# A change to a kernel

A Trainium2 kernel in raw Bass. Each change is traced through the code before it is run; then its result is given, and at the end why.

## The inputs

From the reference program:

~~~python
D_MODEL = 1024
BATCH = 1
SEQ = 256
DEPTH = 1
RET_HEADS = 4
RET_HEAD_DIM = D_MODEL // 2 // RET_HEADS
RET_WIDTH = RET_HEADS * RET_HEAD_DIM
RET_CHUNK = 128
DN_HEADS = 4
DN_HEAD_DIM = D_MODEL // 2 // DN_HEADS
DN_WIDTH = DN_HEADS * DN_HEAD_DIM
DN_CHUNK = 64
CONV_WIDTH = 4
ROPE_THETA = 10000.0
N_GROUPS = 4
EXPERTS_PER_GROUP = 8
N_EXPERTS = N_GROUPS * EXPERTS_PER_GROUP
TOP_K = 2
D_EXPERT = D_MODEL // 2
N_MOD = 6
NORM_EPS = 1e-6
IN_COLS = 4 * RET_WIDTH + 4 * DN_WIDTH + 2 * DN_HEADS
N_MIXERS = 4
EPS = 1e-6
POOL_WINDOWS = (2, 4, 8, 16)
POOL_GROUP = D_MODEL // len(POOL_WINDOWS)
S5_GROUP = 16
S5_GROUPS = D_MODEL // S5_GROUP
S5_STATE = 64
S5_DT_MIN = 1e-3
S5_DT_MAX = 1e-1
LRU_WIDTH = D_MODEL
LRU_BLOCKS = 4
LRU_BLOCK = LRU_WIDTH // LRU_BLOCKS
LRU_CONV = 4
LRU_C = 8.0
SB_HEADS = 16
SB_HEAD_DIM = D_MODEL // SB_HEADS
SB_Q_BLOCK = 128
FFN_HIDDEN = 2816
FFN_CONV = 3
_drawn_inputs = setup_inputs
def setup_inputs(seed=0):
    out = dict(first_inputs(seed))
    for name, value in second_inputs(seed + 1).items():
        if name != "x":
            out[name + "_2"] = value
    return out
def setup_inputs(seed=0):
    import zlib
    import numpy as np
    out = dict(_drawn_inputs(seed))
    spreads = {}
    factors = {'norm1_w': 3.449,
     'dn_norm_w': 4.595,
     'norm2_w': 3.37,
     'b_group': 23.52,
     'b_expert': 4.678,
     'final_norm_w': 102.77,
     'norm_mix_g_2': 74.585,
     'norm_ffn_g_2': 17.694,
     'pool_b_2': 123.33,
     'ffn_conv_b_2': 34.54}
    for name, (base, spread) in spreads.items():
        noise = np.random.default_rng([zlib.crc32(name.encode()), seed]).standard_normal(out[name].shape)
        drawn = base * np.exp(spread * noise) if base else spread * noise
        out[name] = __import__('jax').numpy.asarray(drawn.astype(out[name].dtype))
    for name, factor in factors.items():
        out[name] = (out[name] * factor).astype(out[name].dtype)
    return out
~~~

## The kernel

This version passes the check below. Parts that the changes do not touch are left out, as marked.

~~~python
from contextlib import ExitStack
import numpy as np
import concourse.bass as bass
from concourse import mybir
ALU = mybir.AluOpType
ACT = mybir.ActivationFunctionType
AX = mybir.AxisListType.X
F32 = mybir.dt.float32
F32R = mybir.dt.float32r
I32 = mybir.dt.int32
U32 = mybir.dt.uint32
R = 4
SLOTS = 64
NBLK = 256 // SLOTS
NE = 32
SPARE = 9999.0
# ... lines 17 to 22 stand in the diff
        self.sem, self.n, self.at = sem, 0, {}
    def up(self, *name):
        self.n += 1
        if name:
            self.at[name] = self.n
        return self.sem, 1
    def now(self):
        return self.sem, self.n
    def of(self, *name):
        return self.sem, self.at[name]
class Banks:
    def __init__(self):
        self.turn, self.count, self.kept, self.at = 0, [0] * 8, set(), {}
# ... lines 36 to 40 left out
    def take(self, name, keep):
        while self.turn % 8 in self.kept:
            self.turn += 1
        b = self.turn % 8
        self.turn += 1
        self.count[b] += 1
        self.at[name] = (b, self.count[b])
        if keep:
            self.kept.add(b)
        return b, self.count[b]
class Slots:
    def __init__(self):
        self.count, self.at, self.before, self.inside = {}, {}, {}, {}
    def place(self, name, s, transfers=1):
        self.count[s] = self.count.get(s, 0) + transfers
        self.before[name] = self.inside.get(s)
        self.inside[s] = name
        self.at[name] = (s, self.count[s])
class Route:
    def __init__(self, sem, p, jobs, done, bank_free, banks):
        self.p, self.jobs = p, jobs
        self.mm = done
        self.high_rows, self.low_rows, self.spread_ready = (sem(p + n) for n in ("high_rows", "low_rows", "spread_ready"))
        self.picked, self.silu_done = sem(p + "picked"), sem(p + "silu_done")
        self.bank_free, self.banks = bank_free, banks
    def drained(self, *name):
        b, k = self.banks.at[name]
        return self.bank_free[b], k
def weights_after(i):
    if i == NE - 2:
        return (NE - 1,)
    return (i + 2,) if i + 2 < NE - 1 else ()
# ... lines 73 to 120 left out
def program(nc, I, out):
    where, n_const = layout()
    ctx = ExitStack()
    with ctx:
        def sb(name, shape, dt=F32):
            return ctx.enter_context(nc.sbuf_tensor(name, shape, dt))
        def sem(name):
            return ctx.enter_context(nc.semaphore(name))
        C = sb("consts", [128, 258])
        with ExitStack() as room_v:
            vrow = room_v.enter_context(nc.sbuf_tensor("vrow", [128, 1024], F32))
        vrow_r = sb("vrow_r", [128, 1024], F32R)
        with ExitStack() as room_w:
            ring = room_w.enter_context(nc.sbuf_tensor("ring", [128, R, 4096], F32))
        ring_r = sb("ring_r", [128, R, 4096], F32R)
        X = sb("X", [128, 2, 1024])
        with ExitStack() as room_g:
            gates = room_g.enter_context(nc.sbuf_tensor("gates", [128, 2, 1024], F32))
        gates_r = sb("gates_r", [128, 2, 1024], F32R)
# ... lines 140 to 146 stand in the diff
        room_a = ctx.enter_context(ExitStack())
        def sa(name, shape):
            return room_a.enter_context(nc.sbuf_tensor(name, shape, F32))
        arena = sa("arena", [128, 3, 4096])
        proj = sa("proj", [128, 5, 2, 512])
        with ExitStack() as room_q:
            RQ = room_q.enter_context(nc.sbuf_tensor("RQ", [128, 8, 256], F32))
        RQr = room_a.enter_context(nc.sbuf_tensor("RQ_r", [128, 8, 256], F32R))
        with ExitStack() as room_h:
            hT = room_h.enter_context(nc.sbuf_tensor("hT", [128, 8, 256], F32))
        hTr = room_a.enter_context(nc.sbuf_tensor("hT_r", [128, 8, 256], F32R))
        CB = sa("consts2", [128, n_const - 258])
        part_ = sa("part", [128, 2, 512])
        stacks = sa("stacks", [128, 3, 128])
        WR = sa("WR", [128, 8, 36])
        room_a.close()
        AH, AL = (sb(k, [128, 22, 256], F32R) for k in ("act_h", "act_l"))
        WH, WL = (sb(k, [128, 2, 2048], F32R) for k in ("w_h", "w_l"))
        HH, HL = (sb(k, [128, 8, 256], F32R) for k in ("h_h", "h_l"))
        held = nc.dram_tensor("held", (128, 1024), F32, kind="Internal").ap()
        held_r = nc.dram_tensor("held_r", (128, 1280), F32, kind="Internal").ap()
        PS = [ctx.enter_context(nc.psum_tensor(f"ps{i}", [128, 512], F32)) for i in range(8)]
        def cst(name):
            a, n = where[name]
            return C[:, a:a + n] if a < 258 else CB[:, a - 258:a - 258 + n]
        s_at = [0]
# ... lines 173 to 179 stand in the diff
            n = int(np.prod(shape))
            a = w_at[0]
            w_at[0] += n
            assert w_at[0] <= 1024
# ... lines 184 to 199 left out
        def tok(n):
            return slice(n * 128, (n + 1) * 128)
        ident, incl, strict, ones = cst("ident"), cst("incl"), cst("strict"), cst("ones")
        eps, sel, half = cst("eps"), cst("sel"), cst("nhalf")
# ... lines 204 to 222 left out
        first_at = where["incl"][0] - 258
        w2_first = [CB[:, first_at:first_at + 1024], CB[:, first_at + 1024:first_at + 2048], gates[:, 1, :],
                    hT[:, 0:4, :].rearrange("p a b -> p (a b)")]
# ... lines 226 to 231 stand in the diff
        ss, rr = small(16), small(16)
        tms = [[small(8) for _ in range(3)] for _ in range(2)]
        cols, ccol = small(56), small(8)
        crep = small(256).rearrange("p (a b) -> p a b", a=8)
        modc = small(32).rearrange("p (a c) -> p a c", a=4)
        ab = small(16).rearrange("p (n h) -> p n h", n=2)
        z, az, gl, beta, ea, GC, EG, BE = (small(8).rearrange("p (n h) -> p n h", n=2) for _ in range(8))
        eal = small(4)
        angles_at = s_at[0]
        ang, kk_, cs, sn = (small(128).rearrange("p (n f) -> p n f", n=2) for _ in range(4))
        posf = small(2)
        room = small(1024)
        rt = [room[:, 256 * i:256 * i + 256].rearrange("p (h f) -> p h f", h=4) for i in range(4)]
        OR = [room[:, 512 * n:512 * n + 512].rearrange("p (h d) -> p h d", h=4) for n in range(2)]
        ab_turned = room[:, 0:256]
        AB = room[:, 256:512].rearrange("p (c n) -> p c n", c=8)
        KT = small(512).rearrange("p (h d) -> p h d", h=4)
        seg_slot = (0, 1, None, 2, 3, None)
        heads4 = "p (h d) -> p h d"
        def tap(q, c):
            return cols[:, 12 * q + c:12 * q + c + 1]
        def mixed(n, side):
# ... lines 254 to 259 stand in the diff
        L = ws(2, 36)
        lg = L[:, :, 0:4]
        gm, ohg, sc_g, m2_g = ws(2, 1), ws(2, 4), ws(2, 4), ws(2, 1)
# ... lines 263 to 265 left out
        ohg4 = ohg.unsqueeze(3).to_broadcast([128, 2, 4, 8])
        M = [ws(2, 4, 8), ws(2, 4, 8)]
        flat = [m.rearrange("p n g e -> p n (g e)") for m in M]
# ... lines 269 to 274 stand in the diff
        rows = hT[:, 5, :]
        XR = flat_p[:, 0:2048].rearrange("p (n d) -> p n d", n=2)
        XT2 = flat_p[:, 2048:3072].rearrange("p (e c s) -> p e c s", e=2, c=8)
# ... lines 278 to 294 stand in the diff
        pair_m = [small(2) for _ in range(2)]
        third = small(4).rearrange("p (n g) -> p n g", n=2)
        TH = MX[:, :, :].rearrange("p n (a t) -> p (n a) t", t=256)
        w_f = I["ffn_w_in_2"][0].rearrange("(c p) (a n) -> p c a n", p=128, a=2)
        w_o = I["ffn_w_out_2"][0].rearrange("(c p) n -> p c n", p=128)
# ... lines 300 to 304 left out
        mm, vd, ad, gd = (Tally(sem(n)) for n in ("matmuls_done", "vector_done", "scalar_done", "gpsimd_done"))
        bank_free = [sem(f"bank_free{b}") for b in range(8)]
        banks = Banks()
        slots = [ring[:, i, :] for i in range(R)] + [arena[:, i, :] for i in range(3)]
        slot_full = [sem(f"slot_full{s}") for s in range(R + 3)]
        half_full = [sem(f"half_full{s}") for s in range(R + 3)]
# ... lines 311 to 319 left out
        parts = [(kind, i, half) for kind, i in (("proj", 2), ("proj", 0), ("proj", 1), ("proj", 3), ("proj", 4))
                 for half in range(2)] + [("wo", j, half) for half in range(2) for j in range(2)]
        def part_views(s):
            kind, i, half = parts[s]
            slot, cs = units.at[kind, i][0], slice(2048 * half, 2048 * half + 2048)
            high = ring_r[:, HIGH, 2048 * (s % 2):2048 * (s % 2) + 2048]
# ... lines 326 to 332 stand in the diff
        for i, name in enumerate(moe_order):
            units.place(name, (2, 4, 5, 6, 0, 1, 3)[i % 7])
# ... lines 335 to 341 stand in the diff
        def filled(name):
            s, k = units.at[name]
            return slot_full[s], 16 * k
# ... lines 345 to 347 left out
        def drained(*name):
            b, k = banks.at[name]
            return bank_free[b], k
        (const_in, stacks_in, mods_in, consts2_in, x_in, early_in, small_in, gains_in,
         stored) = (sem(n) for n in ("const_in", "stacks_in", "mods_in", "consts2_in", "x_in", "early_in", "small_in",
                                     "gains_in", "stored"))
        ada_half = sem("ada_half")
        crep_ready, rows_ready, qk_ready, vn_ready, dn_rows, x1_ready = (
            sem(n) for n in ("crep_ready", "rows_ready", "qk_ready", "vn_ready", "dn_rows", "x1_ready"))
        chosen, places_ready, ffn_rows, split_ready, act_ready = (
            sem(n) for n in ("chosen", "places_ready", "ffn_rows", "split_ready", "act_ready"))
        silu_c, qkv_act, qk_squared, softplus_step, qk_exp, exp_decay, head_sq = (
            sem(n) for n in ("silu_c", "qkv_act", "qk_squared", "softplus_step", "qk_exp", "exp_decay", "head_sq"))
        gate_exp, second_sq, mix_rows, w_high, tap_ready, act_high = (
            sem(n) for n in ("gate_exp", "second_sq", "mix_rows", "w_high", "tap_ready", "act_high"))
        pow_ready, gate_rows, decay_ready, masked_ready, rotated, ret_rows, z_weighted, angles = (
            sem(n) for n in ("pow_ready", "gate_rows", "decay_ready", "masked_ready", "rotated", "ret_rows",
                             "z_weighted", "angles"))
        ab_zeroed, chunk_ready_a, chunk_ready_v = sem("ab_zeroed"), sem("chunk_ready_a"), sem("chunk_ready_v")
        rows_made, gated, router_scaled, h2_rows = (sem(n) for n in ("rows_made", "gated", "router_scaled", "h2_rows"))
        gains_zeroed, gains_high, gains_low = (sem(n) for n in ("gains_zeroed", "gains_high", "gains_low"))
        overflow_known, shares_ready = sem("overflow_known"), sem("shares_ready")
        split_high, split_low, rows_high, rows_low, mixed_high, gate2_in = (
            sem(n) for n in ("split_high", "split_low", "rows_high", "rows_low", "mixed_high", "gate2_in"))
        first_sq, third_sq, weighted_half, pool_scaled = (sem(n) for n in ("first_sq", "third_sq", "weighted_half", "pool_scaled"))
        main = Route(sem, "", [(e, 0) for e in range(NE)], mm, bank_free, banks)
        more = Route(sem, "more_", [(e, blk) for e in range(NE) for blk in range(1, NBLK)],
                     Tally(sem("more_matmuls_done")), [sem(f"more_bank_free{b}") for b in range(8)], Banks())
        more_full, more_used = [sem(f"more_full{i}") for i in range(3)], {}
        more_vd = Tally(sem("more_vector_done"))
        spilled, restored = sem("spilled"), sem("restored")
        more_places_ready, more_shares_ready = sem("more_places_ready"), sem("more_shares_ready")
        def tensor_program(pe):
            def take(*name, keep=False):
                b, k = banks.take(name, keep)
                if k > 1:
                    pe.wait_ge(bank_free[b], k - 1)
                return PS[b]
            def turn_over(n):
                b = banks.next()
                if banks.count[b]:
                    pe.wait_ge(bank_free[b], banks.count[b])
                for _ in range(n):
                    pe.matmul(PS[b][:, 0:256], ident, C[:, 0:256], start=True, stop=True)
# ... lines 392 to 401 left out
            def four_chunks(ps, s, n, kind, first=False, final=False):
                half = parts[s][2]
                _, high, low = part_views(s)
# ... lines 405 to 409 left out
            def ada(j, half=None):
                w = unit(("ada", j), 512)
                ps = take("ada", j)
                if half:
                    pe.wait_ge(half, 16)
# ... lines 415 to 423 left out
            def gate_total(j, src):
                ps = take("total", j)
                pe.wait_ge(*drained("ada", j))
                pe.matmul(ps[:, :], sel, src, start=True, stop=True).then_inc(*mm.up("total", j))
            def column_total(seg, half, ps=None):
                ps = ps or take("columns", seg)
                pe.wait_ge(*drained("ada", 2 * seg + half))
# ... lines 431 to 433 left out
                i.then_inc(*mm.up("columns", seg, half))
# ... lines 435 to 458 left out
            second = column_total(1, 0)
# ... lines 460 to 513 left out
            def project(s):
                _, seg, half = parts[s]
# ... lines 516 to 660 left out
            def w_out(n, j, g):
                s = parts.index(("wo", j, g))
                pe.wait_ge(mixed_high, 2 * g + n + 1)
                pe.wait_ge(split_high, s + 1)
                four_chunks(wo[n, j], s, n, 0, first=(g == 0))
                pe.wait_ge(split_low, s + 1)
                four_chunks(wo[n, j], s, n, 1)
                pe.wait_ge(*drained("m_turned", n, g))
                i = four_chunks(wo[n, j], s, n, 2, final=(g == 1))
                if g:
                    i.then_inc(*mm.up("wo", n, j))
                elif n:
                    i.then_inc(*mm.up("part", s))
# ... lines 674 to 681 left out
            for i in range(2):
                pe.wait_ge(*drained("ada", 10 + i))
                t = pe.matmul(ps[64 * i:64 * i + 64, :], sel[:, 0:64], late_part[i], start=True, stop=True)
            t.then_inc(*mm.up("gate2"))
            w_out(0, 0, 1)
            w_out(0, 1, 1)
            turn_mixed(1, 1)
            def turn_x1(n):
# ... lines 690 to 723 stand in the diff
            pe.matmul(ps[:, 32:64], ones, SM[:, 0, :], start=True, stop=False)
            pe.matmul(ps[:, 32:64], strict, SM[:, 1, :], start=False, stop=True).then_inc(*mm.up("rank"))
            ps = take("sizes")
# ... lines 727 to 749 left out
            def aside(i):
                if i == 3:
                    ps = take("fcol")
                    pe.transpose(ps[:, 0:96], stacks[0:96, 1, :], ident[0:96, 0:96])
                    pe.transpose(ps[:, 96:192], stacks[0:96, 2, :], ident[0:96, 0:96]).then_inc(*mm.up("fcol"))
# ... lines 755 to 760 left out
            def past_first():
                for b in range(8):
                    if b not in banks.kept:
                        pe.wait_ge(bank_free[b], banks.count[b])
# ... lines 765 to 768 left out
                for b in range(8):
                    if more.banks.count[b]:
                        pe.wait_ge(more.bank_free[b], more.banks.count[b])
# ... lines 772 to 780 left out
            counts = mm.n, banks.turn, list(banks.count), set(banks.kept)
            with pe.If(some < 1):
                second_half()
            mm.n, banks.turn, banks.count, banks.kept = counts
            with pe.Else():
                past_first()
                second_half()
        def expert_weights(E, kind, i):
# ... lines 789 to 794 stand in the diff
            full = (more_full[s], 16 * (i + 1))
            return ring[:, s, :].rearrange("p (a b) -> p a b", b=1024 if kind == "w2" else 512), full, full
        def tensor_experts(pe, E, acc, low, high, aside, before_first, behind_first):
            end = NE if E is main else high
            def take(*name, keep=False):
                b, k = E.banks.take(name, keep)
                if k > 1:
                    pe.wait_ge(E.bank_free[b], k - 1)
                return PS[b]
# ... lines 804 to 815 left out
            def up(i):
                u1, half1, full1 = expert_weights(E, "w1", i)
                u3, half3, full3 = expert_weights(E, "w3", i)
                ps = take("up", i)
                for k in range(8):
                    if k % 4 == 0:
                        pe.wait_ge(*E.drained("pick", i // 2, k // 4))
                        pe.wait_ge(*(half1 if k == 0 else full1))
                    pe.matmul(ps[0:SLOTS, :], XTe[i % 2][:, k, :], u1[:, k, :], start=(k == 0), stop=(k == 7))
                    if k % 4 == 0:
                        pe.wait_ge(*(half3 if k == 0 else full3))
                    t = pe.matmul(ps[64:64 + SLOTS, :], XTe[i % 2][:, k, :], u3[:, k, :], start=(k == 0), stop=(k == 7))
                    if k == 3:
                        t.then_inc(*E.mm.up("up_half", i))
                t.then_inc(*E.mm.up("up", i))
            def turn_h(i):
                ps = take("turn_h", i)
                src = HD[i % 2].rearrange("s (p c) -> s c p", c=4)
                pe.wait_ge(*E.drained("up", i))
                for c in range(4):
                    t = pe.transpose(ps[:, c * SLOTS:(c + 1) * SLOTS], src[:, c, :], ident[0:SLOTS, 0:SLOTS])
                t.then_inc(*E.mm.up("turn_h", i))
            def down(i):
                u2, half2, full2 = expert_weights(E, "w2", i)
                ps = take("down", i)
                pe.wait_ge(*E.drained("turn_h", i))
# ... lines 842 to 848 stand in the diff
                    if k == 1:
                        t.then_inc(*E.mm.up("down_half", i))
                t.then_inc(*E.mm.up("down", i))
            def combine(i):
                pe.wait_ge(E.spread_ready, i + 1)
                if E is main and i == NE - 1:
# ... lines 855 to 861 left out
            def combine_last(i):
                pe.wait_ge(*E.drained("down", i))
# ... lines 864 to 894 left out
        def tensor_last(pe, take, turn_over):
# ... lines 896 to 970 left out
            acc = [take("out", a) for a in range(4)]
# ... lines 972 to 987 left out
        def vector_program(ve):
            pow_at = [0]
            def full(*name):
                ve.wait_ge(*mm.of(*name))
                return PS[banks.at[name][0]]
            def free(*name):
                return bank_free[banks.at[name][0]], 1
# ... lines 995 to 1019 left out
                ve.tensor_tensor(modc[:, s4, :], ps[:, :, 0], b_mod[:, seg, :], ALU.add).then_inc(*free("columns", seg))
# ... lines 1021 to 1163 left out
            ve.tensor_tensor(UK, v4(ps), DEC[:, 0, :, 127:128].to_broadcast([128, 4, 128]), ALU.mult).then_inc(*free("u0"))
# ... lines 1165 to 1182 left out
            def mixed_low(n, g):
                ps = full("m_turned", n, g)
                ve.wait_ge(mixed_high, 2 * g + n + 1)
                ve.tensor_tensor(hTr[:, 4 * g:4 * g + 4, tok(n)], ps[:, :].rearrange("p (c t) -> p c t", c=4),
                                 row_high[g][:, :, tok(n)].bitcast(F32), ALU.subtract).then_inc(*free("m_turned", n, g))
# ... lines 1188 to 1200 left out
            ve.wait_ge(*drained("columns", 4))
# ... lines 1202 to 1204 left out
            ve.tensor_tensor(WRS, WR[:, :, :], modc[:, 3, :].unsqueeze(2).to_broadcast([128, 8, 36]), ALU.mult).then_inc(router_scaled, 1)
            ve.wait_ge(gate2_in, 32)
            ve.tensor_tensor(g2x, full("gate2")[:, :], bias2, ALU.add).then_inc(*free("gate2"))
            def residual(n, j):
                ps = full("wo", n, j)
                ve.wait_ge(*vd.now())
                ve.tensor_tensor(part_[:, j, :], ps[:, :], gates[:, 0, 512 * j:512 * j + 512], ALU.mult).then_inc(*free("wo", n, j))
                ve.wait_ge(*drained("wo", n, j))
                ve.tensor_tensor(X[:, n, 512 * j:512 * j + 512], X[:, n, 512 * j:512 * j + 512], part_[:, j, :],
                                 ALU.add).then_inc(*(x1_ready, 1) if j else vd.up())
# ... lines 1215 to 1220 stand in the diff
            residual(1, 0)
            copy_x1(0)
            newton(rr[:, 0:1], [q[:, 0:1] for q in tms[0]])
            vd.at["rr0",] = vd.n
# ... lines 1225 to 1232 stand in the diff
                ve.scalar_tensor_tensor(L[:, n, :], full("logits", n)[:, 0:36], rr[:, n:n + 1], rb, ALU.mult, ALU.add).then_inc(*free("logits", n))
            ve.wait_ge(*drained("logits", 0))
            ve.wait_ge(*drained("logits", 1))
            e_all = L[:, :, 4:36].rearrange("p n (g e) -> p n g e", g=4)
            rev_all = cst("rev8").unsqueeze(1).unsqueeze(1).to_broadcast([128, 2, 4, 8])
            def by_group(m):
                return m.unsqueeze(3).to_broadcast([128, 2, 4, 8])
            def before_last():
                ve.wait_ge(vd.sem, vd.n - 1)
# ... lines 1242 to 1307 left out
            def shares():
                ve.wait_ge(*mm.of("shares", 0, 3))
                ve.tensor_copy(of_block(gate_of, 0), PS[banks.at["shares", 0][0]][:, 0:NE]).then_inc(*free("shares", 0))
            def more_lists(blk):
                ve.wait_ge(*(more_vd.now() if blk > 1 else vd.now()))
                ve.tensor_scalar(slot, slot, -float(SLOTS), None, ALU.add).then_inc(*more_vd.up())
# ... lines 1314 to 1385 left out
        def vector_experts(ve, E, end, aside, places, gate_values, behind_first, middle):
            def full(*name):
                ve.wait_ge(*E.mm.of(*name))
                return PS[E.banks.at[name][0]]
            def free(*name):
                return E.bank_free[E.banks.at[name][0]], 1
            def up(i):
                ps = full("up", i)
                ve.wait_ge(E.silu_done, i + 1)
                if i > 1:
                    ve.wait_ge(*E.mm.of("turn_h", i - 2))
                ve.tensor_tensor(HD[i % 2], SL[i % 2], ps[64:64 + SLOTS, :], ALU.mult).then_inc(*free("up", i))
            def turn_h(i):
                ps = full("turn_h", i)
                if i > 1:
                    ve.wait_ge(*E.mm.of("down", i - 2))
                ve.tensor_copy(HTe[i % 2], ps[:, 0:4 * SLOTS].rearrange("p (c s) -> p c s", c=4)).then_inc(*free("turn_h", i))
            def gated_rows(i):
# ... lines 1404 to 1411 left out
                ve.scalar_tensor_tensor(YG, ps[:, :], gate_of[:, col:col + 1], g2x, ALU.mult, ALU.mult).then_inc(*free("down", i))
# ... lines 1413 to 1424 left out
            up(0)
            for i in range(end):
                before_last = E is main and i == NE - 2
# ... lines 1428 to 1436 stand in the diff
                    behind_first()
                gated_rows(i)
                if not (E is main and i in (NE - 3, NE - 1)):
# ... lines 1440 to 1452 left out
        def vector_last(ve, full, free, newton):
# ... lines 1454 to 1525 left out
            for n in range(2):
                for g in range(2):
                    ps = full("f_turned", n, g)
                    ve.wait_ge(act_high, 2 * n + g + 1)
                    ve.tensor_tensor(HL[:, 4 * g:4 * g + 4, tok(n)], ps[:, :].rearrange("p (c t) -> p c t", c=4),
                                     HH[:, 4 * g:4 * g + 4, tok(n)].bitcast(F32), ALU.subtract).then_inc(*free("f_turned", n, g))
# ... lines 1532 to 1566 left out
        def scalar_program(ac):
            def full(*name):
                ac.wait_ge(*mm.of(*name))
                return PS[banks.at[name][0]]
            def free(*name):
                return bank_free[banks.at[name][0]], 1
# ... lines 1573 to 1586 left out
            def ada(j):
# ... lines 1588 to 1595 left out
                if j in (6, 7, 8, 9):
                    half = slice(64 * (j % 2), 64 * (j % 2) + 64)
# ... lines 1598 to 1612 left out
            def higher(s):
                kind, i, _ = parts[s]
                src, high, _ = part_views(s)
# ... lines 1616 to 1663 left out
            def turn_rotated(seg):
                for n in range(2):
                    ps = full("rq", seg, n)
                    ac.copy(RQ[:, 4 * seg:4 * seg + 4, tok(n)], v4(ps)).then_inc(*free("rq", seg, n))
# ... lines 1668 to 1682 left out
            ac.copy(KT, v4(full("kt"))).then_inc(*free("kt"))
# ... lines 1684 to 1714 left out
            def turn_mixed(n, g):
                ps = full("m_turned", n, g)
                ac.copy(row_high[g][:, :, tok(n)], ps[:, :].rearrange("p (c t) -> p c t", c=4)).then_inc(mixed_high, 1)
# ... lines 1718 to 1739 left out
            def turned(n):
                ps = full("x1_turned", n, 0)
                ac.copy(hT[:, 0:4, tok(n)], ps[:, :].rearrange("p (c t) -> p c t", c=4)).then_inc(*free("x1_turned", n, 0))
            def normed_rows(n):
                ac.activation(XR[:, n, :].rearrange("t (c p) -> t c p", c=8), X[:, n, :].rearrange("t (p c) -> t c p", c=8),
                              ACT.Copy, scale=rr[:, n:n + 1]).then_inc(h2_rows, 1)
# ... lines 1746 to 1759 stand in the diff
            ac.activation(eg, eg, ACT.Exp).then_inc(gate_exp, 1)
# ... lines 1761 to 1766 stand in the diff
                    ac.copy(gain_parts[0:4, :], gain_in).then_inc(gains_high, 1)
# ... lines 1768 to 1775 stand in the diff
                some = ac.value_load(flag_i[0:1, 0:1], min_val=0, max_val=1)
                with ac.If(some > 0):
                    ac.wait_ge(spilled, 64)
# ... lines 1779 to 1781 left out
            scalar_experts(ac, main, NE, aside, middle)
# ... lines 1783 to 1792 left out
        def scalar_experts(ac, E, end, aside, middle):
            def up(i):
                ac.wait_ge(*E.mm.of("up", i))
                ps = PS[E.banks.at["up", i][0]]
                if i > 1:
                    ac.wait_ge(*E.drained("up", i - 2))
                ac.activation(SL[i % 2], ps[0:SLOTS, :], ACT.Silu).then_inc(E.silu_done, 1)
            def high(i):
                if i > 1:
                    ac.wait_ge(*E.mm.of("combine", i - 2))
                ac.wait_ge(*E.drained("down", i))
# ... lines 1804 to 1823 left out
        def scalar_last(ac, full, free, row_squares):
# ... lines 1825 to 1852 left out
            for c in range(1, 8, 2):
                ac.activation(hT[:, c, :], full("mix", c)[:, 0:256], ACT.Copy, scale=fcol[:, 176 + c:177 + c]).then_inc(*free("mix", c))
# ... lines 1855 to 1860 left out
            for n in range(2):
                for g in range(2):
                    ps = full("f_turned", n, g)
                    ac.copy(HH[:, 4 * g:4 * g + 4, tok(n)], ps[:, :].rearrange("p (c t) -> p c t", c=4)).then_inc(act_high, 1)
# ... lines 1865 to 1897 left out
        def gpsimd_program(po):
            def power(scale, eps_val, src, tmp):
                m, y, _ = tmp
                po.tensor_scalar(m, src, scale, eps_val, ALU.mult, ALU.add).then_inc(*gd.up())
                po.wait_ge(*gd.now())
                po.tensor_tensor(y, m, half.to_broadcast([128, src.shape[1]]), ALU.pow).then_inc(pow_ready, 1)
            def row_power(*name, n):
                po.wait_ge(*ad.of(*name))
                power(1.0 / 1024, 1e-6, ss[:, n:n + 1], [q[:, 0:1] for q in tms[n]])
            def head_power(turn, n):
                po.wait_ge(*vd.of("head_sum", turn))
# ... lines 1909 to 1914 stand in the diff
            for n in range(2):
                po.tensor_copy(GR[:, n], heads_bc(gl[:, n, :])).then_inc(gate_rows, 1)
                po.tensor_copy(BR[:, n], heads_bc(beta[:, n, :])).then_inc(gate_rows, 1)
            po.wait_ge(*mm.of("dn", 2, 3))
            for g in range(2):
                po.wait_ge(rows_high, g + 1)
                po.tensor_tensor(hTr[:, 4 * g:4 * g + 4, :], hT[:, 4 * g:4 * g + 4, :], row_high[g].bitcast(F32),
# ... lines 1922 to 1934 left out
            def rotate(seg, n):
# ... lines 1936 to 1943 left out
                for q, (xa, tr) in enumerate(((x1, cb), (x2, sb_), (x2, cb), (x1, sb_))):
                    po.tensor_tensor(rt[q], xa, tr, ALU.mult).then_inc(*gd.up())
                po.wait_ge(*gd.now())
# ... lines 1947 to 1963 left out
            po.tensor_copy(posf, posi[:, :]).then_inc(*gd.up())
            po.wait_ge(consts2_in, 16)
            po.wait_ge(*gd.now())
            for n in range(2):
                po.tensor_scalar(ang[:, n, :], cst("freq"), posf[:, n:n + 1], None, ALU.mult).then_inc(*gd.up())
            po.wait_ge(*gd.now())
            po.tensor_scalar(kk_, ang, float(1 / (2 * np.pi)), None, ALU.mult).then_inc(*gd.up())
            po.wait_ge(*gd.now())
            po.tensor_scalar(kk_, kk_, MAGIC, None, ALU.add).then_inc(*gd.up())
            po.wait_ge(*gd.now())
            po.tensor_scalar(kk_, kk_, -MAGIC, None, ALU.add).then_inc(*gd.up())
            for cc in (C1, C2, C3):
                po.wait_ge(*gd.now())
                po.tensor_scalar(cs, kk_, -cc, None, ALU.mult).then_inc(*gd.up())
                po.wait_ge(*gd.now())
                po.tensor_tensor(ang, ang, cs, ALU.add).then_inc(*gd.up())
            po.wait_ge(*gd.now())
# ... lines 1981 to 1998 left out
            row_power("x1_sq", 0, n=0)
            row_power("x1_sq", 1, n=1)
            po.wait_ge(*mm.of("logits", 1))
# ... lines 2002 to 2007 stand in the diff
                             ident[64:128, 96:100].unsqueeze(2).to_broadcast([64, 4, 128]), ALU.add).then_inc(gains_zeroed, 1)
            gpsimd_last(po)
        def gpsimd_last(po):
            def root(y, m):
                po.tensor_tensor(y, m, half.to_broadcast([128, m.shape[1]]), ALU.pow).then_inc(pow_ready, 1)
# ... lines 2013 to 2023 left out
        def sync_program(sp):
            def used(name):
                if name == ("high",):
                    return mm.of("wo", 1, 1)
                kind, i = name
# ... lines 2029 to 2037 left out
            def used_half(name):
                kind = name[0]
# ... lines 2040 to 2042 left out
            def load(name, src):
                s, _ = units.at[name]
# ... lines 2045 to 2053 left out
            w_out = I["w_out"][0, :, :].rearrange("(c p) n -> p c n", p=128)
# ... lines 2055 to 2062 left out
            s, _ = units.at["ada", 3]
# ... lines 2064 to 2071 left out
            sp.dma_start(alog, I["a_log"][0, :].partition_broadcast(128)).then_inc(early_in, 16)
            sp.dma_start(dtb, I["dt_bias"][0, :].partition_broadcast(128)).then_inc(early_in, 16)
            sp.dma_start(CB[:, :], I["consts"][:, 258:n_const]).then_inc(consts2_in, 16)
# ... lines 2075 to 2101 left out
            for i in range(2):
                sp.dma_start(bias2[64 * i:64 * i + 64, :],
                             I["b_ada"][0, 5120 + 512 * i:5632 + 512 * i].partition_broadcast(64)).then_inc(gate2_in, 16)
# ... lines 2105 to 2110 left out
            sp.dma_start(CB[:, first_at:first_at + 2048].rearrange("p (a b) -> p a b", b=1024), w2_src[:, 0:2, :]).then_inc(first_a, 16)
# ... lines 2112 to 2115 left out
            def load_halves(*names):
                for half in range(2):
                    for name in names:
                        s, _ = units.at[name]
                        src = expert(*name)
                        a, inner = src.shape[1] // 2, src.shape[2]
                        dst = slots[s].rearrange("p (a b) -> p a b", b=inner)
                        old = units.before[name]
                        if old is None or old[0] == "dn":
                            sp.wait_ge(*mm.of("o1"))
                            sp.wait_ge(ret_rows, 2)
                        else:
                            sp.wait_ge(*(used(old) if half else used_half(old)))
                        if half:
                            sp.dma_start(dst[:, a:, :], src[:, a:, :]).then_inc(slot_full[s], 16)
                        else:
                            sp.dma_start(dst[:, 0:a, :], src[:, 0:a, :]).then_inc(half_full[s], 16)
            load_halves(("w1", 0))
            load_halves(("w3", 0))
            load_halves(("w1", 1), ("w3", 1))
            def load_rest(i):
                if i:
                    load_halves(("w2", i))
# ... lines 2139 to 2151 stand in the diff
            sp.wait_ge(*mm.of("down_half", FIRST[0]))
            sp.dma_start(CB[:, first_at:first_at + 2048].rearrange("p (a b) -> p a b", b=1024), w2_src[:, 0:2, :]).then_inc(first_a, 16)
            sp.wait_ge(*mm.of("down", FIRST[0]))
            for k in (2, 3):
                sp.dma_start(w2_first[k], w2_src[:, k, :]).then_inc(first_b, 16)
            for i in range(3, MIDDLE - 1):
                load_rest(i)
            load_halves(("w2", MIDDLE - 1))
            sp.wait_ge(overflow_known, 1)
            some = sp.value_load(flag_i[0:1, 0:1], min_val=0, max_val=1)
            with sp.If(some > 0):
                sp.wait_ge(*mm.of("down", MIDDLE - 1))
                N = len(more.jobs)
                sp.wait_ge(main.spread_ready, MIDDLE)
                sp.wait_ge(main.low_rows, 2 * MIDDLE)
                sp.wait_ge(*main.drained("up", MIDDLE))
                for g in range(2):
                    sp.wait_ge(*main.drained("pick", MIDDLE // 2, g))
# ... lines 2170 to 2175 left out
                def load_more(s, i):
                    kind = ("w1", "w3", "w2")[s]
                    src = expert(kind, more.jobs[i][0])
                    if i:
                        sp.wait_ge(*more.mm.of("down" if kind == "w2" else "up", i - 1))
# ... lines 2181 to 2198 left out
            s, _ = units.at["mixer",]
            sp.wait_ge(*used(units.before["mixer",]))
            sp.dma_start(slots[s][:, 0:1536], I["late"]).then_inc(slot_full[s], 16)
            sp.dma_start(slots[s][:, 2048:4096].rearrange("p (a b) -> p a b", b=256),
                         I["pool_w_2"][0].rearrange("g (c p) d -> p (g c) d", p=128)).then_inc(slot_full[s], 16)
# ... lines 2204 to 2212 left out
            for u in range(11):
                s, _ = units.at["fin", u]
# ... lines 2215 to 2218 left out
            for u in range(6):
                nk = min(4, 22 - 4 * u)
                s, _ = units.at["fout", u]
# ... lines 2222 to 2226 left out
        def ffn_part(h):
            s, _ = units.at[ffn_unit(h)]
# ... lines 2229 to 2236 left out
        def _(eng):
            tensor_program(eng)
        @block.vector
        def _(eng):
            vector_program(eng)
        @block.scalar
        def _(eng):
            scalar_program(eng)
        @block.gpsimd
        def _(eng):
            gpsimd_program(eng)
        @block.sync
        def _(eng):
# ... lines 2250 to 2271 left out
~~~

## The check

Each version is built for the chip and then run in the instruction-level simulator with its race detector on. The run must end, and the outputs must be finite and agree with the reference within bounds. A version can fail by a data race, a semaphore race, a deadlock, NaN or inf, wrong values, a read of memory that it has not written, or a refusal by the build. The simulator fills memory that was never written with NaN and refuses most reads of bytes that still belong to an earlier tile. The race detector takes semaphore waits and drains, with what follows from them, as order. Queue order serves between TensorE's matmuls and transposes, except in the row-tile case below; on another engine it does not order a compute instruction's write after an earlier compute instruction's read, whatever the distance. It also counts as data races, when nothing orders them, two engines on one PSUM bank and 32-partition quadrant, reads included; two matmuls from different row tiles of one tiling mode into one bank and quadrant; and two Pool instructions in which different Q7 cores both read or both write the same 16 partitions, the cores being counted from each operand's start partition. A wait on an engine's compute instruction covers its earlier compute instructions. Most reads of SBUF or PSUM bytes last written under another tensor's name are refused, padding included.

## Change 1, to the kernel above

~~~diff
--- before.py
+++ after.py
@@ -17,6 +17,7 @@
 MIDDLE = NE // 2
 SMALL_LOADS = 12 * 16
 WINDOWS = (2, 4, 8, 16)
+SECOND = 1
 FIRST = (0, 2)
 class Tally:
     def __init__(self, sem):
@@ -140,7 +141,7 @@
         with ExitStack() as room_m:
             MX = room_m.enter_context(nc.sbuf_tensor("MX", [128, 2, 1024], F32))
         MXr = sb("MX_r", [128, 2, 1024], F32R)
-        S = sb("S", [128, 3250])
+        S = sb("S", [128, 3322])
         posi = sb("posi", [128, 2], I32)
         row_of, gate_of = sb("row_of", [128, 128]), sb("gate_of", [128, 128])
         flag_i = sb("flag_i", [128, 1], I32)
@@ -173,7 +174,7 @@
         def small(n):
             a = s_at[0]
             s_at[0] += n
-            assert s_at[0] <= 3250
+            assert s_at[0] <= 3322
             return S[:, a:a + n]
         w_at = [0]
         def ws(*shape):
@@ -226,6 +227,7 @@
         late_part = [RQ[:, 4 + 2 * n:6 + 2 * n, :].rearrange("p a b -> p (a b)") for n in range(2)]
         flat_p = proj[:, :, :, :].rearrange("p a b c -> p (a b c)")
         bias2, g2x = flat_p[:, 1536:2048], flat_p[:, 4608:5120]
+        rb_parts, both_halves = small(36), small(36)
         dnw, alog, dtb, rb = small(128), small(4), small(4), small(36)
         b_mod = small(48).rearrange("p (s c) -> p s c", s=6)
         gain = small(16).rearrange("p (a c) -> p a c", a=2)
@@ -254,6 +256,7 @@
             return MX[:, n, 512 * side:512 * side + 512].rearrange(heads4, h=4)
         def segment(seg, n):
             return proj[:, seg, n, :].rearrange(heads4, h=4)
+        w2_second = [vrow[:, :], gates[:, 0, :], room, RQ[:, 0:4, :].rearrange("p a b -> p (a b)")]
         WRS = S[:, angles_at:angles_at + 288].rearrange("p (c n) -> p c n", c=8)
         pick = hT[:, 4:6, :].rearrange("p a b -> p (a b)")[:, 0:4 * SLOTS].rearrange("p (n e s) -> p n e s", e=2, n=2)
         v_ffn, v_fin, v_psc, v_pb = gates[:, 1, :], room, gates[:, 0, :], vrow[:, :]
@@ -269,6 +272,8 @@
         SM, slot, cnt = ws(2, 32), ws(2, 2), ws(1)
         pps, place_of = [ws(2, 32), ws(2, 32)], ws(2, 32)
         Q = [KT[:, i, :] for i in range(4)]
+        LS = KT[:, 0:2, :].rearrange("p a b -> p (a b)")
+        WRS64 = [S[:, angles_at + 36 * k:angles_at + 36 * k + 64] for k in range(8)]
         gate = small(4).rearrange("p (k n) -> p k n", k=2)
         eg, zs, e2, den = ws(2, 4), ws(2, 1), ws(2, 1), ws(2, 1)
         fcol = small(192)
@@ -278,17 +283,17 @@
         XTe = [flat_p[:, 2048 + 512 * i:2560 + 512 * i].rearrange("p (c s) -> p c s", c=8) for i in range(2)]
         HD = [flat_p[0:SLOTS, 3072 + 512 * i:3584 + 512 * i] for i in range(2)]
         HTe = [flat_p[:, 4096 + 256 * i:4352 + 256 * i].rearrange("p (c s) -> p c s", c=4) for i in range(2)]
-        SL = [RQ[0:SLOTS, 2 * i:2 * i + 2, :].rearrange("p a b -> p (a b)") for i in range(2)]
+        SL = [flat_p[64:64 + SLOTS, 3072 + 512 * i:3584 + 512 * i] for i in range(2)]
         YG = RQ[:, 6:8, :].rearrange("p a b -> p (a b)")
         SPREAD = [RQr[:, 4 + i, :] for i in range(2)]
         SPREAD_LAST = RQ[:, 4 + (NE - 1) % 2, :]
         YB = [MXr[:, i, :].rearrange("p (j c) -> p j c", j=2) for i in range(2)]
         ROWC = "p (c n) -> p c n"
         GAINS = (("pool_scale_2", v_psc), ("pool_b_2", v_pb), ("final_norm_w", v_fin), ("norm_ffn_g_2", v_ffn))
-        gain_in = flat_p[64:68, 3072:4096]
-        gain_parts = RQr[64:128, 0:4, :].rearrange("p a b -> p (a b)")
+        gain_in = CB[64:68, first_at:first_at + 1024]
+        gain_parts = hTr[64:128, 0:4, :].rearrange("p a b -> p (a b)")
         gain_sel = hTr[64:128, 6:8, :].rearrange("p a b -> p (a b)").rearrange("p (r t) -> p r t", r=4)
-        FIRST_GAIN = 6
+        FIRST_GAIN = 7
         YP = pool_[:, 0:4096].rearrange("p (q n c) -> p q n c", q=2, n=2)
         V = [YP[:, 0, n, :] for n in range(2)]
         sv, both = small(2), small(4).rearrange("p (n q) -> p n q", n=2)
@@ -326,7 +331,7 @@
             return ring[:, slot, cs], high, ring_r[:, slot, cs]
         moe_order = [("w1", 0), ("w3", 0), ("w1", 1), ("w3", 1)]
         for i in range(NE):
-            if i not in FIRST:
+            if i not in FIRST and i != SECOND:
                 moe_order += [("w2", i)]
             for k in weights_after(i):
                 moe_order += [("w1", k), ("w3", k)]
@@ -335,7 +340,7 @@
         units.place(("mixer",), 0, 2)
         for i, name in enumerate([("fin", u) for u in range(11)] + [("fout", u) for u in range(6)]):
             units.place(name, (1, 3, 2, 0)[i % R], 2 if name[0] == "fin" else 1)
-        first_a, first_b = sem("first_down_a"), sem("first_down_b")
+        first_a, first_b, second_in = sem("first_down_a"), sem("first_down_b"), sem("second_down")
         def unit(name, inner):
             s, _ = units.at[name]
             return slots[s].rearrange("p (a b) -> p a b", b=inner)
@@ -690,34 +695,48 @@
                 pe.wait_ge(x1_ready, n + 1)
                 for g in range(2):
                     four_turned(("x1_turned", n, g), lambda c: eights(X[:, n, :], 4 * g + c))
-            def logits(n):
-                ps = take("logits", n)
+            def logit_parts(n):
+                ps = take("logit_parts", n)
                 if n == 0:
                     pe.wait_ge(router_scaled, 1)
                 pe.wait_ge(*drained("x1_turned", n, 0))
                 pe.wait_ge(*drained("x1_turned", n, 1))
-                for k in range(8):
-                    i = pe.matmul(ps[:, 0:36], hT[:, k, tok(n)], WRS[:, k, :], start=(k == 0), stop=(k == 7))
-                i.then_inc(*mm.up("logits", n))
-            w_out(1, 0, 1)
-            turn_x1(0)
-            w_out(1, 1, 1)
-            banks.kept.clear()
-            ps = take("rb")
-            pe.wait_ge(*drained("columns", 3))
-            for k in range(8):
-                i = pe.matmul(ps[:, 0:36], modc[:, 2, k:k + 1].to_broadcast([128, 128]), WR[:, k, 0:36],
-                              start=(k == 0), stop=(k == 7))
-            i.then_inc(*mm.up("rb"))
-            turn_x1(1)
-            logits(0)
-            logits(1)
-            acc = []
-            for n in range(2):
+                for k in range(4):
+                    for half in range(2):
+                        i = pe.matmul(ps[64 * half:64 * half + 64, 0:128], WRS64[4 * half + k], hT[:, 4 * half + k, tok(n)],
+                                      start=(k == 0), stop=(k == 3))
+                i.then_inc(*mm.up("logit_parts", n))
+            def logits(n):
+                ps = take("logits", n)
+                pe.wait_ge(*drained("logit_parts", n))
+                pe.matmul(ps[:, 0:36], LS[:, tok(n)], both_halves, start=True, stop=True).then_inc(*mm.up("logits", n))
+            def start_sums(n):
                 for j in range(2):
                     acc.append(take("x2", n, j, keep=True))
                     pe.matmul(acc[-1][:, :], ident, X[:, n, 512 * j:512 * j + 512], start=True, stop=False)
-            turn_over(1)
+            ps = take("rb_parts")
+            pe.wait_ge(*drained("columns", 3))
+            for k in range(2):
+                for q in range(4):
+                    i = pe.matmul(ps[32 * q:32 * q + 32, 0:36], modc[:, 2, 4 * k + q:4 * k + q + 1].to_broadcast([128, 32]),
+                                  WR[:, 4 * k + q, 0:36], start=(k == 0), stop=(k == 1))
+            i.then_inc(*mm.up("rb_parts"))
+            w_out(1, 0, 1)
+            turn_x1(0)
+            ps = take("rb")
+            pe.wait_ge(*drained("rb_parts"))
+            pe.matmul(ps[:, 0:36], sel, rb_parts, start=True, stop=True).then_inc(*mm.up("rb"))
+            w_out(1, 1, 1)
+            banks.kept.clear()
+            acc = []
+            start_sums(0)
+            turn_x1(1)
+            logit_parts(0)
+            logit_parts(1)
+            logits(0)
+            logits(1)
+            start_sums(1)
+            turn_over(4)
             ps = take("rank")
             pe.wait_ge(chosen, 1)
             pe.matmul(ps[:, 0:32], strict, SM[:, 0, :], start=True, stop=True)
@@ -789,6 +808,8 @@
             if E is main and kind == "w2" and i in FIRST:
                 turn = FIRST.index(i) + 1
                 return w2_first, (first_a, 16 * turn), (first_b, 32 * turn)
+            if E is main and kind == "w2" and i == SECOND:
+                return w2_second, (second_in, 64), (second_in, 64)
             if E is main:
                 return unit((kind, i), 1024 if kind == "w2" else 512), filled_half((kind, i)), filled((kind, i))
             s = ("w1", "w3", "w2").index(kind)
@@ -842,7 +863,7 @@
                 for k in range(4):
                     if k % 2 == 0:
                         pe.wait_ge(*(half2 if k == 0 else full2))
-                    w = u2[k] if E is main and i in FIRST else u2[:, k, :]
+                    w = u2[k] if E is main and i in (*FIRST, SECOND) else u2[:, k, :]
                     pe.matmul(ps[0:SLOTS, :], HTe[i % 2][:, k, :], w[:, 0:512], start=(k == 0), stop=(k == 3))
                     t = pe.matmul(ps[64:64 + SLOTS, :], HTe[i % 2][:, k, :], w[:, 512:1024],
                                   start=(k == 0), stop=(k == 3))
@@ -1215,6 +1236,7 @@
             residual(0, 0)
             residual(0, 1)
             mixed_low(1, 1)
+            ve.tensor_copy(rb_parts, full("rb_parts")[:, 0:36]).then_inc(*free("rb_parts"))
             def copy_x1(n):
                 ps = full("x1_turned", n, 1)
                 ve.tensor_copy(hT[:, 4:8, tok(n)], ps[:, :].rearrange("p (c t) -> p c t", c=4)).then_inc(*free("x1_turned", n, 1))
@@ -1225,8 +1247,12 @@
             residual(1, 1)
             ve.tensor_tensor(rb, rb, full("rb")[:, 0:36], ALU.add).then_inc(*free("rb"))
             copy_x1(1)
+            def copy_logits(n):
+                ve.tensor_copy(LS[:, tok(n)], full("logit_parts", n)[:, 0:128]).then_inc(*free("logit_parts", n))
+            copy_logits(0)
             newton(rr[:, 1:2], [q[:, 0:1] for q in tms[1]])
             vd.at["rr",] = vd.n
+            copy_logits(1)
             ve.wait_ge(*drained("rb"))
             ve.wait_ge(*vd.of("rr"))
             for n in range(2):
@@ -1428,9 +1454,9 @@
                 if i % 2 == 0 and i + 2 < end:
                     vector_pick(ve, E, i + 2)
                     vector_pick(ve, E, i + 3)
+                turn_h(i)
                 if i + 1 < end and not before_last:
                     up(i + 1)
-                turn_h(i)
                 if before_last:
                     low_part(i - 1)
                 if behind_first and i == 0:
@@ -1746,14 +1772,14 @@
             turned(0)
             ac.wait_ge(*vd.of("rr0"))
             normed_rows(0)
-            turned(1)
             ac.wait_ge(x1_ready, 2)
             row_squares("x1_sq", 1, src=X[:, 1, :], junk=MX[:, 1, :], to=ss[:, 1:2])
+            turned(1)
             ac.wait_ge(*vd.of("rr"))
             normed_rows(1)
-            for r, (name, _) in enumerate(GAINS):
-                row = I[name] if name == "final_norm_w" else I[name][0, :]
-                ac.dma_start(gain_in[r:r + 1, :], row.partition_broadcast(1)).then_inc(gains_in, 16)
+            second = I["w2"][0][SECOND].rearrange("(p c) n -> p c n", c=4)
+            for k in range(4):
+                ac.dma_start(w2_second[k], second[:, k, :]).then_inc(second_in, 16)
             ac.wait_ge(*drained("columns", 3))
             scalar_rows(ac, main, 0)
             ac.wait_ge(*vd.of("eg"))
@@ -1761,6 +1787,11 @@
             ac.wait_ge(*vd.of("e2"))
             ac.activation(e2, e2, ACT.Exp).then_inc(gate_exp, 1)
             def aside(i):
+                if i == FIRST_GAIN - 3:
+                    ac.wait_ge(*mm.of("down", FIRST[-1]))
+                    for r, (name, _) in enumerate(GAINS):
+                        row = I[name] if name == "final_norm_w" else I[name][0, :]
+                        ac.dma_start(gain_in[r:r + 1, :], row.partition_broadcast(1)).then_inc(gains_in, 16)
                 if i == FIRST_GAIN - 2:
                     ac.wait_ge(gains_in, 64)
                     ac.wait_ge(gains_zeroed, 2)
@@ -1768,8 +1799,6 @@
                 q = i - FIRST_GAIN
                 if 0 <= q < 8:
                     row = GAINS[q // 2][1]
-                    if row is v_ffn:
-                        ac.wait_ge(*mm.of("down", FIRST[-1]))
                     ac.copy(row[:, col_range(q % 2)], full("gain", q)[:, :]).then_inc(*free("gain", q))
             def middle():
                 ac.wait_ge(overflow_known, 1)
@@ -1909,6 +1938,7 @@
                 power(1.0 / 128, 1e-6, ss[:, 4 * n + 4:4 * n + 8], [q[:, 4:8] for q in tms[n]])
             po.memset(AB, 0.0).then_inc(ab_zeroed, 1)
             po.wait_ge(const_in, 16)
+            po.tensor_tensor(both_halves, ident[:, 0:36], ident[:, 64:100], ALU.add).then_inc(*gd.up())
             for n in range(2):
                 row_power("x_sq", n, n=n)
             po.wait_ge(*vd.of("gates"))
@@ -2002,6 +2032,7 @@
             for j in range(4):
                 po.tensor_scalar(rows[:, 64 * j:64 * j + 64], cst("places")[:, 0:64], 64.0 * j, None, ALU.add).then_inc(rows_made, 1)
             po.wait_ge(rows_made, 4)
+            po.wait_ge(*mm.of("down", FIRST[-1]))
             po.memset(gain_parts.bitcast(F32), 0.0).then_inc(gains_zeroed, 1)
             po.wait_ge(gains_zeroed, 1)
             po.tensor_tensor(gain_sel, ident[64:128, 64:68].unsqueeze(2).to_broadcast([64, 4, 128]),
@@ -2139,13 +2170,12 @@
                 for k in weights_after(i):
                     load_halves(("w1", k), ("w3", k))
             load_rest(0)
-            load_halves(("w2", 1))
+            load_halves(("w1", 3))
             sp.wait_ge(*mm.of("wo", 1, 1))
             sp.dma_start(w2_first[2], w2_src[:, 2, :]).then_inc(first_b, 16)
             sp.wait_ge(*mm.of("logits", 1))
             sp.dma_start(w2_first[3], w2_src[:, 3, :]).then_inc(first_b, 16)
-            for k in weights_after(1):
-                load_halves(("w1", k), ("w3", k))
+            load_halves(("w3", 3))
             for k in weights_after(2):
                 load_halves(("w1", k), ("w3", k))
             w2_src = I["w2"][0][FIRST[1]].rearrange("(p c) n -> p c n", c=4)
~~~

### Trace

1. Hunks in order.
   - `SECOND = 1` is added; S grows from 3250 to 3322 columns, with `rb_parts` and `both_halves` (36 each).
   - `w2_second` views vrow, gates[:,0], room and RQ[:,0:4]. `LS` views KT[:,0:2] and `WRS64` views S.
   - SL moves to flat_p[64:128, 3072:4096], `gain_in` to CB[64:68], `gain_parts` to hTr[64:128, 0:4]; `FIRST_GAIN` becomes 7.
   - ("w2", 1) leaves `moe_order`; semaphore `second_in` is new.
   - TensorE: `rb_parts`, `rb`, `logit_parts`, `logits` and `start_sums` are rearranged, and `turn_over(4)`.
   - `down` indexes `u2[k]` for expert 1 as well.
   - VectorE: copies of rb_parts and logit parts, and turn_h(i) before up(i+1).
   - ScalarE: turned(1) follows row_squares, four DMAs for w2 of expert 1 are added, and the gain loads move to aside(4).
   - GpSimd: builds `both_halves` and waits on down 2 before its memset.
   - Sync: w1 3 and w3 3 are split around two waits.

2. Space. The two new pieces take 72 columns and 3322 - 3250 = 72, so the assert in `small` holds as before. Growth is 288 bytes per partition.

3. Logit arithmetic. `ps[64 * half:64 * half + 64, 0:128]` takes M=64, N=128, K=128 and chunks 4*half+k: half 0 uses 0..3, half 1 uses 4..7. The halves are column tiles in different quadrants, so each `start` clears only its own quadrants' bits, as the Trainium skill says under PSUM. `both_halves` is ident[:,0:36] + ident[:,64:100], so `logits` gives LS[m,t] + LS[64+m,t], the full sum. Rows 36..63 and 100..127 meet zero weights. Are those rows finite? WRS64[7] spans columns 252..316 from `angles_at`; WRS ends at 288, and 288..316 lie in `cs` (256..384), which `po.tensor_scalar(cs, kk_, -cc...` writes whole, inside the same tensor S. The values are finite.

4. Order of these operands. PE waits router_scaled; WRS itself overwrites part of cs, so its vector write already has to follow the angle users. `both_halves` is written by Pool after const_in and before the row_power calls, whose pow_ready vector's newton consumes; PE waits on later vector work. LS is written by `copy_logits`, and `logits(n)` waits drained("logit_parts", n). KT's earlier readers belong to the delta net, ahead of wo. Q shares KT; its writers are in left-out lines, while the printed vector work consumes the logits before routing.

5. rb. Each quadrant q sums chunks q and 4+q, with 32 equal rows. `sel` already folds ada parts made from crep, which is 32 columns wide for each chunk, so the four-quadrant sum has the same form; sel's contents are left out. PE waits drained("rb_parts"). Does WR arrive before the earlier read? Formerly x1_ready stood ahead; now drained("columns", 3) does. Its vector add reads b_mod; which load semaphore covers WR is in left-out lines. The printed lines show no fault, but this stays uncertain.

6. Waits in a circle? PE: rb_parts, w_out(1,0,1), turn_x1(0), rb, w_out(1,1,1), x2 00/01, turn_x1(1), parts, logits. Vector: residual(0,*), mixed_low(1,1), rb_parts copy, residual(1,0), copy_x1(0), newton, residual(1,1), rb, copy_x1(1), parts 0, newton, parts 1. Each vector wait on PE names work issued before anything PE needs from later vector steps. ScalarE's turned(1) now waits x1_ready 2, which residual(1,1) gives without needing x1_turned(1). logit_parts(1) then gets it. start_sums(0) follows x1_ready 1 and start_sums(1) follows x1_ready 2, so X is settled; `take` waits the bank's earlier drain.

7. SL. `activation(SL, ps[0:64])` writes partitions 64..127; vector reads SL and ps[64:128] and writes HD at 0..63. Only one tensor input is in PSUM and one in SBUF, both legal. The write for i waits drained("up", i-2), which covers the last reader. The old occupant of those rows, `gain_in`, has moved away.

8. w2_second. The DMAs follow `vd.of("rr")`: vector has passed residual(1,1), the last use of gates[:,0] printed, and PE has finished wo(1,1), so row_high and earlier room work are past. Four transfers make 64, and PE waits `(second_in, 64)`, the full count. The layout "(p c) n" with c=4 equals w2_src's. Overwriting by gains: copies start at aside(7), and aside(4) waited `mm.of("down", FIRST[-1])`, i.e. down 2, issued after down 1. That wait also replaces the removed one for v_ffn.

9. Gains. gain_in lies in w2_first[0]; gain_parts in w2_first[3]. ScalarE DMAs after down 2 and Pool memsets after down 2, so both readers are finished. The sync loads of those bytes came before down 2. The memset writes all of hTr[64:128,0:4] under hT_r before PE reads it, replacing bytes under hT. aside(5) waits gains_in 64 and gains_zeroed 2. Could ScalarE at aside(4) block down 2? down 2 needs up 2 and turn_h 2, served earlier. Last gain: 7+7 = 14, below MIDDLE = 16.

10. Slots. Order 0..9: w1 0 (2), w3 0 (4), w1 1 (5), w3 1 (6), w1 2 (0), w3 2 (1), w1 3 (3), w3 3 (2), w1 4 (4), w3 4 (5); then w2 3 (6), w1 5 (0). Sync issues the same order. w1 3 inherits the slot and position w2 1 had; w3 3 waits on w1 0, i.e. up 0. A middle trip: w1 7 is index 17, slot 6, behind w2 3, so it waits down 3, before up 7. End: 64 + 29 = 93 units; the last holders of slots 0, 1, 3, 2 are w2 29, w2 30, w1 31 and w3 31, all used before the mixer and fin units are needed.

11. Overflow branch: does the shift put a live unit in ring 0..2 when `load_more` writes there? Loaded by then: w1/w3 through 16 and w2 through 15. `down` 15 and drained up 16 are waited, so every slot is spent whatever its number.

12. Vector turn_h(i) before up(i+1): PE's turn_h(i) needs drained up i, and up(i+1) waits turn_h(i-1). No cycle appears; the exact PE loop is left out.

13. Weighing. The riskiest printed access is w2_second under regions that gains later fill; `ac.wait_ge(*mm.of("down", FIRST[-1]))` closes it. WR's early read and the unseen expert loop leave residual doubt. The forecast is a pass.

Verdict before the run: it passes the check (chance of passing: 80 in 100).

### Result

The version passed the check. It also gave the right result on a Trainium2 chip.

## Why change 1 passed

A near version failed with a semaphore race:

~~~text
SemaphoreRace: PE (I-1508) waits for semaphore $128 second_down >= 32, which can be met by Activation (I-16258) (incremented it to 16), Activation (I-16259) (incremented it to 32) and also by Activation (I-16260) (incremented it to 48), Activation (I-16261) (incremented it to 64): on hardware the wait may pass after either.
~~~

From that version to this one:

~~~diff
--- before.py
+++ after.py
@@ -810,5 +810,5 @@
                 return w2_first, (first_a, 16 * turn), (first_b, 32 * turn)
             if E is main and kind == "w2" and i == SECOND:
-                return w2_second, (second_in, 32), (second_in, 64)
+                return w2_second, (second_in, 64), (second_in, 64)
             if E is main:
                 return unit((kind, i), 1024 if kind == "w2" else 512), filled_half((kind, i)), filled((kind, i))
~~~

The riskiest point is the new load of `w2_second`. ScalarE issues four DMAs in a row, `ac.dma_start(w2_second[k], second[:, k, :]).then_inc(second_in, 16)`, with no wait between them, so all four can be in flight on one semaphore. TensorE's `down` reads `u2[0]` and `u2[1]` after the half wait, and `u2[2]` and `u2[3]` after the full wait. The line that keeps this right is `return w2_second, (second_in, 64), (second_in, 64)`: 4 × 16 = 64 is reached only when every transfer has landed.

The near version differs only in `(second_in, 32)`. Its message says that `second_down >= 32` can be met by the transfers that bring the count to 16 and 32, and also by those that bring it to 48 and 64. So 32 does not name the first two. The Trainium skill's DMA page gives the same rule: when DMAs in flight share a semaphore, early engine completions of a later one can fill the count. The message and the page agree.

`first_a` may use 16 and then 32 because sync waits `mm.of("down_half", FIRST[0])` before its second load, so only one round is open. The gain copies that later refill gates[:, 0], room and vrow follow `ac.wait_ge(*mm.of("down", FIRST[-1]))`.

The trace in hindsight. The forecast was right. Step 8 decided it: four transfers make 64 and TensorE waits for 64. It called this the full count without saying that a lower value would be a race, which the near version's run shows. Step 13 put the main risk in the later reuse of the regions; step 8 closes that too, while step 9 covers the gain staging in w2_first.

Recounted: 36 + 36 = 72 columns; 64 + 29 = 93 units; index 17 takes slot 6, as does index 10; the last gain is at 14.

Steps 5 and 12 rested on left-out lines (the load of WR, the contents of `sel`, the expert loop). The simulator pass settles WR's early read and the absence of a cycle there on the paths that it ran; the right result on the chip is a separate run.

To carry over. When a change issues several DMAs back to back on one semaphore, check that every wait on it asks for the sum of all their increments, or that the rounds are ordered, for instance by a wait; where nothing orders them, a partial count names no particular transfer.
